# Two-layer sequence trunk: HGRN, RWKV-style, S5 and mLSTM mixers with FFN

A Trainium2 kernel in Tile, and a series of changes to it. Each change is traced through the code, then its result is given.

The kernel runs a 512-step, 1024-channel sequence through two layers of normalisation, mixers and a gated FFN; the large projections split fp32 operands into F32R high and low parts and sum three matmuls. In layer 0 the generators of the `hgrn` heads and of the `rw_*` stages are stepped in turn by `weave` and `beside` as `PRM['prog']` lists them, and that stepping fixes the order in which the code writes its tiles. The `rw_*` stages prepare 64-step chunks, pass 32x32 blocks through the DRAM tiles `scr_a` and `scr_u` to and from `rw_inverse` on GpSimd, and then solve and chain them with matmuls into `rtile` slots, of which there are three. `hgrn` builds `att` from a level-0 product under a mask and five levels of `V.copy_predicated`, with masks taken from `con`. Tile derives waits from the accesses to the tiles, and a tile whose tag has no free slot waits at its first write.

## The kernel

This version passes the check below. Parts that the changes do not touch are left out, as marked.

~~~python
import math
from contextlib import ExitStack
import numpy as np
import concourse.bass as bass
import concourse.tile as tile
from concourse import mybir
from concourse._compat import with_exitstack
F32 = mybir.dt.float32
F32R = mybir.dt.float32r
U32 = mybir.dt.uint32
AF = mybir.ActivationFunctionType
ALU = mybir.AluOpType
ADD, SUB, MUL, MAX, MIN = ALU.add, ALU.subtract, ALU.mult, ALU.max, ALU.min
P = 128
SEQ = 512
DM = 1024
KD = DM // P
HID = 2816
KH = HID // P
RMS_EPS = 1e-6
GN_EPS = 64e-5
HALF = (slice(0, 64), slice(64, 128))
KAPPA = math.exp(-0.5)
_PSPEC = [
# ... lines 25 to 31 left out
PCOL = {}
# ... lines 33 to 36 left out
NPAR = _n
C_ID = 0
C_M7 = 128
C_BO = C_M7 + 128 + 64
C_MST = C_BO + 128
C_I2 = C_MST + 128
NCON = C_I2 + 64
# ... lines 44 to 46 left out
def _constants():
    c = np.zeros((P, NCON), np.float32)
    c[:, C_ID:C_ID + P] = np.eye(P)
    s = np.arange(P)[:, None]
    t = np.arange(P)[None, :]
    c[:, C_M7:C_M7 + P] = (s == t) | ((s % 2 == 0) & (t == s + 1))
    for n in (32, 16, 8, 4, 2):
        m = 64 // n
        c[:, C_M7 + P + m:C_M7 + P + 2 * m] = (s // (2 * n) == t[:, :m]) & (s % (2 * n) < n)
    c[:, C_BO:C_BO + P] = s // 64 == t // 64
    tt = np.arange(64)[None, :]
    c[:, C_MST:C_MST + 64] = (s % 64) < tt
# ... lines 59 to 65 left out
def _mlstm_perm():
    p = []
    for h in range(4):
        p += list(range(h * 192, h * 192 + 128))
    for h in range(4):
        p += list(range(h * 192 + 128, h * 192 + 192))
    return np.array(p)
def _cols(w, cols):
    a = w[:, cols]
    k, n = a.shape
    a = a.reshape(k // P, P, n // P, P)
    return np.ascontiguousarray(a.transpose(2, 1, 0, 3).reshape(n // P, P, k))
def _rows(w, cols, per):
    a = w[:, cols]
    k, n = a.shape
    a = a.reshape(k // (P * per), per, P, n)
    return np.ascontiguousarray(a.transpose(0, 2, 1, 3).reshape(k // (P * per), P, per * n))
def _layout(i):
# ... lines 84 to 87 left out
    def put(name, v):
        v = v.reshape(-1, P).T
        par[:, PCOL[name]:PCOL[name] + v.shape[1]] = v
# ... lines 91 to 109 left out
    o["par"] = par
    o["con"], o["con2"] = _constants()
    we = i["w_in_even"][0]
    b0 = 2048
# ... lines 114 to 158 left out
    def gp(a):
        return a.reshape(8, 2 * 64, *a.shape[2:])
# ... lines 161 to 163 left out
    s5[:, 16:24] = np.repeat(i["c_log_step"][0].reshape(8, 2), 64, axis=1).T
    for j, n in enumerate(("c_b_re", "c_b_im")):
        s5[:, 24 + j * 128:24 + (j + 1) * 128] = gp(i[n][0]).transpose(1, 0, 2).reshape(P, 128)
    for j, n in enumerate(("c_c_re", "c_c_im")):
        a = i[n][0].transpose(0, 2, 1)
        s5[:, 280 + j * 128:280 + (j + 1) * 128] = gp(a).transpose(1, 0, 2).reshape(P, 128)
    o["s5"] = s5
    o["glu"] = _cols(i["c_glu_w"][0], np.arange(256)).transpose(1, 0, 2).reshape(P, 512).copy()
    return o
PRM = {'a': 2, 'b': 14, 'c': (0, 1, 2, 3), 'seq': ['L', 'P0', 'P1', 'H0', 'P2', 'P3', 'H1', 'H2', 'H3'], 'm': {}, 'prog': [[('F', 'P1')], [('rwp', 0, 0), ('F', 'H0')], [('inv', 0, 0), ('rwp', 0, 1)], [('inv', 0, 1), ('rwd', 0, 0), ('F', 'P3')], [('rwd', 0, 1), ('rwp', 1, 0), ('F', 'H1')], [('inv', 1, 0), ('rwp', 1, 1), ('F', 'H2')], [('inv', 1, 1), ('rwd', 1, 0), ('F', 'H3')]], 'e': 0.3, 'k': 10.0, 'hb': (0, 1, 2, 3), 'ha': (0, 1, 2, 3), 'hk': (0, 1, 2, 3), 'dq': 'gggg'}
@with_exitstack
def trunk(ctx: ExitStack, tc: tile.TileContext, A, out, dbg=None, start=0):
    nc = tc.nc
    V, S, G, T = nc.vector, nc.scalar, nc.gpsimd, nc.tensor
    PS = bass.MemoryType.PSUM
    def tap(name, ap):
        if dbg is not None and name in dbg:
            nc.sync.dma_start(dbg[name], ap)
    class Pools:
        def __init__(self):
            self.st = ExitStack()
        def pool(self, name, bufs=1, **kw):
            return self.st.enter_context(tc.tile_pool(name=name, bufs=bufs, **kw))
        def close(self):
            self.st.close()
    WP = 256
    const = ctx.enter_context(tc.tile_pool(name="const", bufs=1))
    whl = ctx.enter_context(tc.tile_pool(name="whl", bufs=2 * 1024 // WP))
    psd = ctx.enter_context(tc.tile_pool(name="psd", bufs=2, space=PS))
    ps0 = ExitStack()
    psm = [ps0.enter_context(tc.tile_pool(name="psm", bufs=3, space=PS))]
    psr = ps0.enter_context(tc.tile_pool(name="psr", bufs=3, space=PS))
    dram = ctx.enter_context(tc.tile_pool(name="dram", bufs=1, space=bass.MemoryType.DRAM))
    NOSYNC = mybir.DependencyInfo(mybir.DependencyClass.NoSync, mybir.DependencyReason.DATA)
    SETS = {AF.Exp: "natural_log_exp_and_others", AF.Ln: "natural_log_exp_and_others",
# ... lines 199 to 201 left out
    def act(o, i, f, bias=0.0, scale=1.0):
        want = SETS.get(f)
        if want is not None and want != epoch["set"]:
            ld = S.preload_act_table_set(want)
            for u in epoch["users"]:
                tc.add_manual_dep(ld.ins, u, NOSYNC, reason="table")
            epoch.update(set=want, load=ld.ins.name, users=[])
        a = S.activation(o, i, f, bias=bias, scale=scale)
        if want is not None:
            tc.add_manual_dep(a.ins, epoch["load"], NOSYNC, reason="table")
            epoch["users"].append(a.ins.name)
    def sigmoid(o, x, nbias=0.0):
        act(o, x, AF.Exp, bias=nbias, scale=-1.0)
        act(o, o, AF.Ln, bias=1.0)
        act(o, o, AF.Exp, scale=-1.0)
    def newton(r_, v, t):
        act(t, r_, AF.Square)
        V.scalar_tensor_tensor(t, v, -0.5, t, MUL, MUL)
        V.scalar_tensor_tensor(r_, t, 1.5, r_, ADD, MUL)
    def mm(o, w, a, start=True, stop=True):
        T.matmul(o, w, a, start=start, stop=stop)
    def mtile(name="m"):
        return psm[-1].tile([P, SEQ], F32, tag="m", name=name)
    def rtile(name="r"):
        return psr.tile([P, SEQ], F32, tag="r", name=name)
    def dtile():
        return psd.tile([P, SEQ], F32, tag="d", name="d")
    def bc(ap, n):
        return ap.unsqueeze(1).to_broadcast([ap.shape[0], n, ap.shape[1]])
    order = []
    if start < 1:
        for s in PRM["seq"]:
            nm, a, b = {"L": ("wB", 0, 2), "P": ("wB", 2, 3), "H": ("wA", 0, 4)}[s[0]]
            a += b * int(s[1:] or 0)
# ... lines 236 to 248 left out
    def onpool(unit, part):
        return PRM["a"] <= unit < PRM["b"] and part in PRM["c"]
    ready = []
    wlast = []
    pos = [0, 0]
    AHEAD = 1
    def wissue():
        nm, u, c0, n = order[pos[1]]
        raw = whl.tile([P, 1024], F32, tag="raw", name="raw", bufs=2)
        nc.sync.dma_start(raw[:, :n], A[nm][u][:, c0:c0 + n])
        parts = []
        last = nm == "wD1" and u == KD - 1
        if last and c0 == 0:
            wlast.extend(htiles()[:2])
        for c in range(0, n, WP):
# ... lines 264 to 266 left out
            else:
                hi = whl.tile([P, WP], F32R, tag="hi", name="hi")
                lo = whl.tile([P, WP], F32R, tag="lo", name="lo")
# ... lines 270 to 273 left out
    def wget(nm):
        assert order[pos[0]][0] == nm, (nm, order[pos[0]])
        while pos[1] <= pos[0] + AHEAD and pos[1] < len(order):
            wissue()
        pos[0] += 1
        return ready[pos[0] - 1]
    def split(h, l, src, eng=V):
        S.copy(h, src)
        eng.tensor_tensor(l, src, h.bitcast(F32), SUB)
    def mm3(ps, wh, wl, ah, al, first, last):
        mm(ps, wh, ah, first, False)
        mm(ps, wh, al, False, False)
        mm(ps, wl, ah, False, last)
    later = []
    early = [0]
    def defer(f):
        later.append(f)
        early[0] = PRM.get("d", 2)
    def flush():
        while later:
            later.pop(0)()
# ... lines 295 to 307 left out
    def run(gen, until=None):
        while True:
            try:
                if next(gen) == until and until is not None:
                    return None
            except StopIteration as e:
                return e.value
    def proj(nm, hh, hl):
        return run(projg(nm, hh, hl))
    def weave(*streams):
        live = [[0.0, j, g, m] for j, (g, m) in enumerate(streams)]
        while live:
            e = min(live, key=lambda t: t[:2])
            v = next(e[2], None)
            if v is None or v == e[3]:
                live.remove(e)
            elif not isinstance(v, str):
                e[0] += v
    def scaled(gen, f):
        for v in gen:
            yield v * f
    def beside(*gens):
        gens = list(gens)
        n = len(gens)
        while gens:
            for g in list(gens):
                v = next(g, None)
                if v is None:
                    gens.remove(g)
                else:
                    yield v / n
    class Norm:
        def __init__(self, pool, gname, hh, hl, rstd, eng):
            self.pool, self.g, self.hh, self.hl, self.rstd, self.eng = pool, gname, hh, hl, rstd, eng
            self.n = 0
        def step(self, k, x):
            pool = self.pool
            if self.hh is not None:
                act(self.hh[:, k, :], x, AF.Copy, scale=pc(self.g, k))
                V.scalar_tensor_tensor(self.hl[:, k, :], x, pc(self.g, k), self.hh[:, k, :].bitcast(F32), MUL, SUB)
            if not self.n:
                act(self.rstd, x, AF.Square)
            else:
                sq = pool.tile([P, SEQ], F32, tag="sq", name="sq", bufs=2)
                act(sq, x, AF.Square)
                self.eng.tensor_tensor(self.rstd, self.rstd, sq, ADD)
            self.n += 1
        def stats(self):
            ps = mtile()
            mm(ps, ones, self.rstd)
            v, t = (self.pool.tile([P, SEQ], F32, tag="sq", name="sq", bufs=2) for _ in range(2))
            V.tensor_scalar(v, ps, 1.0 / DM, RMS_EPS, MUL, ADD)
            act(self.rstd, v, AF.Ln)
            act(self.rstd, self.rstd, AF.Exp, scale=-0.5)
            newton(self.rstd, v, t)
    con = const.tile([P, NCON], F32, name="con")
    par = const.tile([P, NPAR], F32, name="par")
    def pc(name, j=0):
        c = PCOL[name] + j
        return par[:, c:c + 1]
    nc.sync.dma_start(par, A["par"])
    S.preload_act_table_set("natural_log_exp_and_others")
    ident = con[:, C_ID:C_ID + P]
    blk1 = con[:, C_BO:C_BO + P]
    id2 = con[:, C_I2:C_I2 + 64]
    ones = const.tile([P, P], F32, name="ones")
    V.memset(ones, 1.0)
    rst64 = const.tile([P, 256], F32, name="rst64")
    V.memset(rst64, 1.0)
    V.memset(rst64.rearrange("p (c t) -> p c t", t=64)[:, :, 0:1], 0.0)
    cb = const.tile([P, 8], F32, name="cb")
    for j, v in enumerate((RMS_EPS, GN_EPS, 10.0 * math.log(2.0), math.pi / 2)):
        V.memset(cb[:, j:j + 1], v)
    B_RMS, B_GN, B_KK, B_PI2 = (cb[:, j:j + 1] for j in range(4))
    ph = ctx.enter_context(tc.tile_pool(name="h", bufs=1, side="right"))
    def htiles():
        return (ph.tile([P, KD, SEQ], F32R, tag="hh", name="hh"), ph.tile([P, KD, SEQ], F32R, tag="hl", name="hl"),
                ph.tile([P, SEQ], F32, tag="rstd", name="rstd"))
    def xtiles(st, src):
        px = st.pool("x", side="right")
        x = [px.tile([P, SEQ], F32, name=f"x{k}") for k in range(KD)]
        for k in range(KD):
            nc.scalar.dma_start(x[k], src[k])
        return x
    def halves(f):
        for h in range(2):
            f(HALF[h], slice(64 * h, 64 * h + 64))
    scr_wt = dram.tile([P, 2, 8, P], F32, name="scr_wt")
    scr_cl = dram.tile([P, 2, 8, 9, 16], F32, name="scr_cl")
    scr_k = dram.tile([32, 8, 240], F32, name="scr_k")
    scr_lam = dram.tile([P, 2, 6, 8], F32, name="scr_lam")
    def s5_setup(p5):
        sp = p5.tile([P, 24 + 512], F32, name="sp")
        nc.sync.dma_start(sp, A["s5"])
        yield 0
        sm = p5.tile([P, 24, 8], F32, name="sm")
# ... lines 404 to 424 left out
        pwr = p5.tile([P, 8, 9], F32, name="pwr")
        pwi = p5.tile([P, 8, 9], F32, name="pwi")
# ... lines 427 to 435 left out
        ct = [p5.tile([P, 2 * 9 * 16], F32, name=f"ct{j}") for j in range(2)]
# ... lines 437 to 459 left out
        for a, n in ((1, 1), (2, 2), (4, 4)):
            shp = [P, 8, n]
            cmul(V, pwr[:, :, a + 1:a + 1 + n], pwi[:, :, a + 1:a + 1 + n],
                 pwr[:, :, 1:1 + n], pwi[:, :, 1:1 + n],
                 pwr[:, :, a:a + 1].to_broadcast(shp), pwi[:, :, a:a + 1].to_broadcast(shp), shp)
        yield 0
        lam = p5.tile([P, 2, 6, 8], F32, name="lam")
        V.tensor_copy(lam[:, 0, 0, :], pwr[:, :, 8])
        V.tensor_copy(lam[:, 1, 0, :], pwi[:, :, 8])
        for k in range(5):
            cmul(V, lam[:, 0, k + 1, :], lam[:, 1, k + 1, :], lam[:, 0, k, :], lam[:, 1, k, :],
                 lam[:, 0, k, :], lam[:, 1, k, :], [P, 8])
        nc.sync.dma_start(scr_lam, lam)
        bre, bim, cre, cim = (sp[:, 24 + 128 * j:24 + 128 * (j + 1)].rearrange("p (a h) -> p a h", h=16)
                              for j in range(4))
        bbr = p5.tile([P, 8, 16], F32, name="bbr")
        bbi = p5.tile([P, 8, 16], F32, name="bbi")
        shp = [P, 8, 16]
        cmul(V, bbr, bbi, cfr.unsqueeze(2).to_broadcast(shp), cfi.unsqueeze(2).to_broadcast(shp), bre, bim, shp)
        for b in range(4):
            q = slice(2 * b, 2 * b + 2)
            wd = p5.tile([P, 2, 2, 8, 16], F32, tag="wd", name="wd")
            cl = p5.tile([P, 2, 2, 9, 16], F32, tag="cl", name="cl")
            for o, n, m_r, m_i in ((wd, 8, bbr, bbi), (cl, 9, cre, cim)):
                yield 0
                shp = [P, 2, n, 16]
                cmul(G, o[:, 0], o[:, 1], pwr[:, q, 0:n].unsqueeze(3).to_broadcast(shp),
                     pwi[:, q, 0:n].unsqueeze(3).to_broadcast(shp), m_r[:, q].unsqueeze(2).to_broadcast(shp),
                     m_i[:, q].unsqueeze(2).to_broadcast(shp), shp)
            G.tensor_scalar(cl[:, 1], cl[:, 1], -1.0, None, MUL)
            bbd = p5.tile([P, 2, 2, 32], F32, tag="bbd", name="bbd")
# ... lines 491 to 495 left out
            kks = p5.tile([32, 2, 240], F32, tag="kks", name="kks")
            G.memset(kks[:, :, 0:112], 0.0)
            yield 0
            nc.sync.dma_start(scr_cl[:, :, q], cl)
            ps = mtile()
            for r in range(2):
# ... lines 502 to 504 left out
            wt = p5.tile([P, 2, 2, P], F32, tag="wt", name="wt")
# ... lines 506 to 512 left out
            yield 0
            nc.sync.dma_start(scr_wt[:, :, q], wt)
            nc.sync.dma_start(scr_k[:, q], kks)
    def layer0():
        hh, hl, rstd = htiles()
# ... lines 518 to 523 left out
        for k in range(KD):
            xk = px.tile([P, SEQ], F32, name=f"x{k}")
            nc.sync.dma_start(xk, A["xT"][:, k, :])
            x.append(xk)
            if k in (0, KD - 1):
                wissue()
        nc.sync.dma_start(con, A["con"])
        lora = pu.tile([P, 1024], F32, name="lora")
        nc.sync.dma_start(lora, A["lora"])
        for k in range(KD):
            nrm.step(k, x[k])
        defer(nrm.stats)
        lbt = pu.tile([P, 8, 4], F32, name="lbt")
        t0, t1, t2 = (par[:, PCOL[f"lb{j}"]:PCOL[f"lb{j}"] + 4] for j in range(3))
        V.tensor_tensor(lbt[:, 0, :], t0, t1, MAX)
        V.tensor_tensor(lbt[:, 0, :], lbt[:, 0, :], t2, MAX)
        for j, l in enumerate((t0, t1, t2)):
            V.tensor_tensor(lbt[:, 1 + j, :], l, lbt[:, 0, :], SUB)
        act(lbt[:, 1:4, :], lbt[:, 1:4, :], AF.Exp)
# ... lines 543 to 547 left out
        nwa = pu.tile([P, 8], F32, name="nwa")
        V.tensor_scalar(nwa, par[:, PCOL["w0"]:PCOL["w0"] + 8], -1.0, None, MUL)
        oka = pu.tile([P, 4], F32, name="oka")
        V.tensor_scalar(oka, par[:, PCOL["ka"]:PCOL["ka"] + 4], -1.0, 1.0, MUL, ADD)
        omu = pu.tile([P, 14], F32, name="omu")
        V.tensor_scalar(omu, par[:, PCOL["mu_r"]:PCOL["mu_r"] + 14], -1.0, 1.0, MUL, ADD)
        scr_ya = dram.tile([4, P, SEQ], F32, name="scr_ya")
        scr_yb = dram.tile([2, P, SEQ], F32, name="scr_yb")
        scr_a = dram.tile([2, 2, 2, 2, 2, 4, 32, 32], F32, name="scr_a")
        scr_u = dram.tile([2, 2, 2, 2, 2, 4, 32, 32], F32, name="scr_u")
        mlev = con[:, C_M7 + P:C_M7 + P + 64].bitcast(U32)
        mst = con[:, C_MST:C_MST + 64]
        min_ = con[:, C_MST + 64:C_MST + 128]
        mboth = con[:, C_MST:C_MST + 128]
        N2 = 256
        praw = l0.pool("raw")
        sl = Pools()
        pl = sl.pool("rw")
        def ring(name):
            return pa.tile([P, SEQ], F32, tag="ring", name=name, bufs=5)
        def pair(t, n):
            v = t.rearrange("p (b h t) -> p b h t", h=2, t=n)
            return v[:, :, 0, :], v[:, :, 1, :]
        def hgrn(h):
            us = []
            for j in range(4):
                ps = yield from projg("wA", hh, hl)
                u = ring("vf") if j == 3 else pa.tile([P, SEQ], F32, tag=f"u{j}", name=f"u{j}")
# ... lines 576 to 582 left out
            vt = pa.tile([P, SEQ], F32, tag="vt", name="vt")
# ... lines 584 to 593 left out
            k = pa.tile([P, SEQ], F32, tag="k", name="k", bufs=1)
            V.tensor_scalar(k, f, -1.0, 1.0, MUL, ADD)
            act(f, f, AF.Ln)
            c = pa.tile([P, SEQ], F32, tag="c", name="c", bufs=1)
            for j in range(2):
                V.tensor_tensor_scan(c[:, j * N2:(j + 1) * N2], rst64, f[:, j * N2:(j + 1) * N2], 0.0, MUL, ADD)
            att = pa.tile([P, SEQ], F32, tag="att", name="att", bufs=1)
            a3 = att.rearrange("p (b t) -> p b t", t=P)
            e0 = ring("e0")
            e1 = ring("e1")
# ... lines 604 to 610 left out
            for l, n in enumerate((1, 32, 16, 8, 4, 2)):
                pp = mtile()
                if n > 1:
                    e = ring("e")
                    ea, eb = pair(e, n)
                    ca, cb_ = pair(c, n)
                    mid = ca[:, :, n - 1:n].to_broadcast([P, SEQ // (2 * n), n])
                    (V if h in PRM["hb"] else G).tensor_tensor(eb, cb_, mid, SUB)
                    (V if h in PRM["ha"] else G).tensor_tensor(ea, mid, ca, SUB)
                    act(e, e, AF.Exp)
                    V.tensor_tensor(eb, eb, pair(q, n)[1], MUL)
                    V.tensor_tensor(ea, ea, pair(k, n)[0], MUL)
                    m = 64 // n
                    for b in range(4):
                        mm(pp[:, b * 64:(b + 1) * 64], e[:, b * P:(b + 1) * P], eb[:, b * m:(b + 1) * m, :])
                    V.copy_predicated(att.rearrange("p (b j h t) -> p b j h t", j=m, h=2, t=n)[:, :, :, 1, :],
                                      mlev[:, m:2 * m].unsqueeze(1).unsqueeze(3).to_broadcast([P, 4, m, n]),
                                      pp[:, 0:256].rearrange("p (b j t) -> p b j t", j=m, t=n))
                else:
                    for b in range(4):
                        t = slice(b * P, (b + 1) * P)
                        mm(pp[:, t], e0[:, t], e1[:, t])
                    V.tensor_tensor(a3, pp.rearrange("p (b t) -> p b t", t=P), bc(con[:, C_M7:C_M7 + P], 4), MUL)
                yield 1.0
            c3 = c.rearrange("p (c t) -> p c t", t=64)
# ... lines 636 to 638 left out
            kd = ring("kd")
            (V if h in PRM["hk"] else G).tensor_tensor(kd.rearrange("p (c t) -> p c t", t=64), c3[:, :, 63:64].to_broadcast([P, 8, 64]), c3, SUB)
            act(kd, kd, AF.Exp)
            V.tensor_tensor(kd, kd, k, MUL)
# ... lines 643 to 654 left out
            st = pa.tile([P, 7, P], F32, tag="st", name="st")
# ... lines 656 to 661 left out
            for b in range(4):
                t = slice(b * P, (b + 1) * P)
                mm(po[:, t], vt[:, t], att[:, t], True, False)
                for i in (2 * b, 2 * b + 1):
                    if i > 0:
# ... lines 667 to 682 left out
            V.scalar_tensor_tensor(y, y, pc("a_norm", h), sg, MUL, MUL)
            nc.sync.dma_start(scr_ya[h], y)
            tap(f"ya{h}", y)
        def zeroed(name, shape):
            t = pl.tile(shape, F32, tag=name, name=name)
            G.memset(t, 0.0)
            return t
        bbs = [zeroed(f"bb{j}", [P, 4, P]) for j in range(2)]
        kbs = [zeroed(f"kb{j}", [P, 4, P]) for j in range(2)]
        aks = [zeroed(f"ak{j}", [P, 4, P]) for j in range(2)]
        ubs = [zeroed(f"ub{j}", [P, 4, P]) for j in range(2)]
        ams = [zeroed(f"amb{j}", [P, 4, P]) for j in range(1)]
        wus = [zeroed(f"wu{j}", [P, 4, 2, P]) for j in range(2)]
        sbs = [zeroed(f"sb{j}", [P, P]) for j in range(2)]
        hst = [pl.tile([P, P], F32, name=f"hs{j}") for j in range(2)]
        def rset(j):
            return dict(ar=pl.tile([P, 4, 2, 64], F32, name=f"ar{j}"),
                        pb=pl.tile([P, 4, 2, 64], F32, name=f"pb{j}"),
                        kr=pl.tile([P, 4, 2, 64], F32, name=f"kr{j}"),
                        y=pl.tile([P, 4, 2, 64], F32, name=f"y{j}"),
                        vbd=zeroed(f"vbd{j}", [P, 4, P]),
                        am=pl.tile([P, 4, 32], F32, name=f"am{j}"),
                        bon=pl.tile([P, N2], F32, name=f"bon{j}"),
                        dc=pl.tile([P, 4], F32, name=f"dc{j}"))
        sets = [rset(j) for j in range(4)]
        which = {(g, p): sets[2 * (p % 2) + g] for g in range(2) for p in range(4)}
        def c4(t):
            return t.rearrange("p (c t) -> p c t", t=64)
        def t2(name):
            return pl.tile([P, N2], F32, tag="t", name=name, bufs=PRM.get("t", 7))
        sg_t = {}
        def rw_gates(q, g):
            hs = slice(g * N2, (g + 1) * N2)
            ps, pa_ = rtile(), rtile()
            for j in range(2):
                p = 2 * q + j
                c = slice(j * N2, (j + 1) * N2)
                mm(ps[:, c], lora[96:128, p * P:(p + 1) * P], la0[96:128, hs])
                mm(pa_[:, c], lora[0:32, 512 + p * P:512 + (p + 1) * P], la1[0:32, hs])
                s = pl.tile([P, N2], F32, tag="s", name="s", bufs=2)
                a = pl.tile([P, N2], F32, tag="a", name="a", bufs=2)
                sigmoid(s, ps[:, c], nwa[:, p:p + 1])
                sigmoid(a, pa_[:, c], nwa[:, 4 + p:5 + p])
                sg_t[g, p] = (s, a)
            yield 2.0
        def dq(j):
            return {"s": nc.sync, "g": G, "a": S}[PRM["dq"][j]]
        def rw_prep(g, p):
            hs = slice(g * N2, (g + 1) * N2)
            k, r, v = (t[:, hs] for t in rkv[p])
            s, a = sg_t[g, p]
            R = which[g, p]
            ar, pb, kr, y, vbd = (R[n] for n in ("ar", "pb", "kr", "y", "vbd"))
            bb, kb, ak = bbs[p % 2], kbs[p % 2], aks[p % 2]
            c = t2("c")
            V.tensor_tensor_scan(c, rst64, s, 0.0, MUL, ADD)
            V.tensor_tensor(s, c, s, SUB)
            er, ea, ek = t2("er"), t2("ea"), t2("ek")
            act(er, c, AF.Exp, scale=-KAPPA)
            act(ea, s, AF.Exp, scale=-KAPPA)
            act(ek, c, AF.Exp, scale=KAPPA)
            V.tensor_copy(R["dc"].unsqueeze(2), c4(er)[:, :, 63:64])
            yield 2.0
            sq = c
            act(sq, k, AF.Square, scale=pc("kk", p))
            ps = rtile()
            mm(ps[:, 0:N2], blk1, sq)
            rn = t2("rn")
            V.tensor_scalar(rn, ps[:, 0:N2], 1e-24, None, MAX)
            act(sq, rn, AF.Ln, scale=float(2 ** 20))
            act(sq, sq, AF.Exp, scale=-0.5, bias=B_KK)
# ... lines 754 to 764 left out
            V.scalar_tensor_tensor(sq, r, pc("rk", p), a, MUL, MUL)
            mm(ps[:, N2:], blk1, sq)
            V.tensor_tensor(R["bon"], ps[:, N2:], v, MUL)
            yield 1.0
            ps = rtile()
# ... lines 770 to 780 left out
            for h in range(2):
                for b in range(2):
                    q = 64 * h + 32 * b
                    dq(0).dma_start(scr_a[p // 2, g, p % 2, h, b].rearrange("c s t -> s c t"),
                                      pb[q:q + 32, :, 0, 32 * b:32 * b + 32])
            V.tensor_copy(R["am"], pb[:, :, 0, 32:64])
            tx = [rtile(), rtile()]
# ... lines 788 to 805 left out
            for i in range(4):
                mm(ps[:, i * 64:(i + 1) * 64], ak[:, i, :], vc[:, i * 64:(i + 1) * 64])
            S.copy(y[:, :, 1, :], c4(ps[:, 0:N2]))
        def rw_inverse(q, g):
            iu = pl.tile([32, 32, 32], F32, tag="iu", name="iu")
            dq(1).dma_start(iu, scr_a[q, g].rearrange("p h b c s t -> (p h b c) s t"))
            G.memset(iu.rearrange("p a b -> p (a b)")[:, 0:1024:33], 1.0)
            for j in range(1, 31):
                n = 31 - j
                t3 = pl.tile([32, N2], F32, tag="ti", name="ti")[:, 0:j * n].rearrange("p (a b) -> p a b", b=n)
                G.tensor_tensor(t3, iu[:, j:j + 1, j + 1:].to_broadcast([32, j, n]),
                                iu[:, 0:j, j:j + 1].to_broadcast([32, j, n]), MUL)
                G.tensor_tensor(iu[:, 0:j, j + 1:], iu[:, 0:j, j + 1:], t3, ADD)
                yield 1.2
            dq(2).dma_start(scr_u[q, g].rearrange("p h b c s t -> (p h b c) s t"), iu)
        def rw_solve(g, p):
            R = which[g, p]
            ar, pb, y = (R[n] for n in ("ar", "pb", "y"))
            ub, am, wu = ubs[p % 2], ams[0], wus[p % 2]
            for h in range(2):
                for b in range(2):
                    q = 64 * h + 32 * b
                    dq(3).dma_start(ub[q:q + 32, :, q:q + 32], scr_u[p // 2, g, p % 2, h, b].rearrange("c s t -> s c t"))
                V.tensor_copy(am[64 * h:64 * h + 32, :, 64 * h + 32:64 * h + 64], R["am"][64 * h:64 * h + 32])
            yf = y.rearrange("p c a t -> p c (a t)")
            z = pl.tile([P, 4, P], F32, tag="z", name="z", bufs=2)
            yield 2.0
            ps = rtile()
            for i in range(4):
                mm(ps[:, i * P:(i + 1) * P], ub[:, i, :], yf[:, i, :])
            S.copy(z.rearrange("p c t -> p (c t)"), ps)
            yield 1.5
            ps = rtile()
            for i in range(4):
                mm(ps[:, i * P:(i + 1) * P], am[:, i, :], z[:, i, :])
            V.tensor_tensor(z.rearrange("p c t -> p (c t)"), yf.rearrange("p c t -> p (c t)"), ps, ADD)
            yield 1.5
            ps = rtile()
            for i in range(4):
                mm(ps[:, i * P:(i + 1) * P], ub[:, i, :], z[:, i, :])
            p4 = ps.rearrange("p (c a t) -> p c a t", a=2, t=64)
            S.copy(wu[HALF[0], :, :, 0:64], p4[HALF[0]])
            V.tensor_copy(wu[HALF[1], :, :, 64:128], p4[HALF[1]])
            yield 1.5
            ps = rtile()
            for i in range(4):
                mm(ps[:, i * P:(i + 1) * P], wu[:, i, 0, :], pb[:, i].rearrange("p a t -> p (a t)"))
            mr = ar.rearrange("p c a t -> p c (a t)")
            V.tensor_tensor(mr.rearrange("p c t -> p (c t)"), mr.rearrange("p c t -> p (c t)"), ps, ADD)
            yield 1.0
        def rw_chain(g, p):
            hs = slice(g * N2, (g + 1) * N2)
            R = which[g, p]
            ar, pb, kr, vbd, dc = (R[n] for n in ("ar", "pb", "kr", "vbd", "dc"))
            mr = ar.rearrange("p c a t -> p c (a t)")
            wu, sb, hb = wus[p % 2], sbs[p % 2], hst[p % 2]
            py_ = rtile()
            for c in range(4):
# ... lines 864 to 867 left out
                if not first:
                    mm(o, hb, mr[:, c, :], False, True)
                if not (g == 1 and c == 3):
                    S.copy(sb[HALF[0], 0:64], o[HALF[0], 0:64])
# ... lines 872 to 875 left out
                    yield 1.0
                    V.tensor_scalar(hb, pt[:, 0:P], dc[:, c:c + 1], None, MUL)
                yield 1.5
            ys, sq = (kr.rearrange("p c a t -> p (c a t)")[:, j * N2:(j + 1) * N2] for j in range(2))
            S.copy(c4(ys), py_.rearrange("p (c a t) -> p c a t", a=2, t=64)[:, :, 1, :])
            yield 1.0
            pm = rtile()
            mm(pm[:, 0:N2], blk1, ys)
            V.scalar_tensor_tensor(ys, pm[:, 0:N2], -1.0 / 64, ys, MUL, ADD)
            act(sq, ys, AF.Square)
            yield 1.5
            mm(pm[:, N2:], blk1, sq)
            v, tmp = (R["y"].rearrange("p c a t -> p (c a t)")[:, j * N2:(j + 1) * N2] for j in range(2))
            V.tensor_scalar(v, pm[:, N2:], 1.0 / 64, GN_EPS, MUL, ADD)
            act(sq, v, AF.Ln)
            act(sq, sq, AF.Exp, scale=-0.5)
# ... lines 892 to 896 left out
            pg = rtile()
            mm(pg[:, 0:N2], lora[0:96, p * P:(p + 1) * P], la0[0:96, hs])
            V.tensor_tensor(R["bon"], ys, pg[:, 0:N2], MUL)
            tap(f"yb{p}_{g}", R["bon"])
            if p < 2:
                nc.sync.dma_start(scr_yb[p][:, hs], R["bon"])
        def shifted(ps, j, dst):
            ur = pu.tile([P, SEQ + 1], F32, tag="ur", name="ur")
            V.memset(ur[:, 0:1], 0.0)
            V.tensor_tensor(ur[:, 1:], ps, rstd, MUL)
            act(dst, ur[:, 1:], AF.Copy, scale=omu[:, j:j + 1])
            V.scalar_tensor_tensor(dst, ur[:, :SEQ], pc("mu_r", j), dst, MUL, ADD)
        la0 = pu.tile([P, SEQ], F32, tag="la0", name="la0")
        la1 = pu.tile([P, SEQ], F32, tag="la1", name="la1")
        rkv = [None] * 4
        yhl = [None] * 8
        def rw_proj(p):
            rkv[p] = []
            for j, m in enumerate((4, 0, 8)):
                ps = yield from projg("wB", hh, hl)
                u = praw.tile([P, SEQ], F32, tag=f"raw{p % 2}{j}", name=f"raw{p}{j}")
                shifted(ps, m + p, u)
                rkv[p].append(u)
        def rw_lora():
            ps = yield from projg("wB", hh, hl)
            shifted(ps, 12, la0)
            act(la0[0:96], la0[0:96], AF.Sigmoid)
            act(la0[96:128], la0[96:128], AF.Tanh)
            ps = yield from projg("wB", hh, hl)
            shifted(ps, 13, la1)
        def dense():
            for s in PRM["seq"]:
                yield from {"L": rw_lora, "P": rw_proj, "H": hgrn}[s[0]](*map(int, s[1:]))
                yield s
        def rwp(q, g):
            yield from rw_gates(q, g)
            yield from beside(rw_prep(g, 2 * q), rw_prep(g, 2 * q + 1))
        def rwd(q, g):
            yield from rw_solve(g, 2 * q)
            yield from rw_solve(g, 2 * q + 1)
            yield from beside(rw_chain(g, 2 * q), rw_chain(g, 2 * q + 1))
        F = dense()
        run(F, "L")
        sx.close()
        sa = Pools()
        pa = sa.pool("hg", side="right")
        kinds = dict(rwp=rwp, rwd=rwd, inv=rw_inverse, gates=rw_gates, prep=rw_prep, solve=rw_solve, chain=rw_chain)
        def build(s):
            if s[0] == "then":
                for c in s[1:]:
                    yield from build(c)
            elif s[0] == "beside":
                yield from beside(*(build(c) for c in s[1:]))
            else:
                yield from scaled(kinds[s[0]](*s[1:]), PRM["m"].get(s[0], 1.0))
# ... lines 952 to 960 left out
        def ytile():
            pool, tag = free.pop(0)
            return pool.tile([P, SEQ], F32R, tag=tag, name="ysp")
        def outa():
            for k in (0, 1, 2, 4, 5, 3):
                yhl[k] = (ytile(), ytile())
                raw = pl.tile([P, SEQ], F32, tag=f"ak{k % 2}", name="yraw")
# ... lines 968 to 986 left out
    def ffn(l, x, hh, hl, rstd, pf, on_ready, side=()):
# ... lines 988 to 990 left out
        for n in range(KH):
            pg = proj(f"wGU{l}", hh, hl)
            g1 = pf.tile([P, SEQ], F32, tag="g1", name="g1", bufs=2)
# ... lines 994 to 998 left out
            ah.append(pf.tile([P, SEQ], F32R, name=f"ah{n}"))
            al.append(pf.tile([P, SEQ], F32R, name=f"al{n}"))
# ... lines 1001 to 1019 left out
    scr_x = dram.tile([KD, P, SEQ], F32, name="scr_x")
    if start < 1:
# ... lines 1022 to 1038 left out
        psm.append(ctx.enter_context(tc.tile_pool(name="psn", bufs=6, space=PS)))
# ... lines 1040 to 1044 left out
        def ready0(n):
            if not box:
                box.extend(htiles())
                box.append(Norm(pn, "g_mix1", *box, G))
            box[3].step(n, x[n])
            nc.scalar.dma_start(scr_x[n], x[n])
            tap(f"x2_{n}", x[n])
# ... lines 1052 to 1068 left out
    scr_c = dram.tile([2, 8, 16, 8, 64], F32, name="scr_c")
    scr_y = dram.tile([16, 16, 8, 64], F32, name="scr_y")
    ALL = slice(0, P)
    ROW = (64, 0, 96, 32)
    HD = 1.0 / math.sqrt(192.0)
    s1 = Pools()
    p1 = s1.pool("u1")
    yc = [p1.tile([P, SEQ], F32, name=f"yc{n}") for n in range(2)]
    smq = Pools()
    pq = smq.pool("mq")
    con2 = pq.tile([P, NCON2], F32, name="con2")
    nc.scalar.dma_start(con2, A["con2"])
    neg = con2[:, C2_NEG:C2_NEG + P]
    vt1 = pq.tile([P, 4, SEQ], F32, name="vt1")
    vt2 = pq.tile([P, 4, 4, P], F32, name="vt2")
# ... lines 1084 to 1086 left out
    qt = [pq.tile([P, SEQ], F32, tag=f"qt{n}", name=f"qt{n}") for n in range(6)]
    ka = [pq.tile([P, SEQ], F32, tag=f"ka{n}", name=f"ka{n}") for n in range(4)]
    kb_ = [pq.tile([P, SEQ], F32, tag=f"kb{n}", name=f"kb{n}") for n in range(4)]
    for h in range(4):
        G.memset(kb_[h][HALF[1 - h % 2]], 0.0)
    so = [pq.tile([P, SEQ], F32, name=f"so{n}") for n in range(6)]
    emx = pq.tile([P, SEQ], F32, name="emx")
    nmx = pq.tile([P, SEQ], F32, name="nmx")
    agc = pq.tile([P, 40], F32, name="agc")
    gates_u = []
    def conv(ps, name, n, dst, urgent):
        ur = pcv.tile([P, SEQ + 3], F32, tag="ur", name="ur", bufs=2)
        V.memset(ur[:, 0:3], 0.0)
        V.tensor_tensor(ur[:, 3:], ps, rstd, MUL)
        t = pcv.tile([P, SEQ], F32, tag="ct", name="ct", bufs=2)
# ... lines 1102 to 1107 left out
        else:
            sg = pcv.tile([P, SEQ], F32, tag="cs", name="cs")
# ... lines 1110 to 1112 left out
    def qk(g):
        for n in (2 * g, 4 + g, 2 * g + 1):
            ps = yield from projg("wQ", hh, hl)
            conv(ps, "cq", n, [(ALL, qt[n])], g == 0)
            ps = yield from projg("wK", hh, hl)
            if n < 4:
                dst = [(ALL, ka[n])]
            else:
                dst = [(HALF[j], kb_[2 * (n - 4) + j]) for j in range(2)]
            conv(ps, "ck", n, dst, g == 0)
    def ogate(g):
        for n in (2 * g, 4 + g, 2 * g + 1):
            ps = yield from projg("wS", hh, hl)
            V.tensor_tensor(so[n], ps, rstd, MUL)
            if g == 0:
                act(so[n], so[n], AF.Tanh, scale=0.5)
                V.tensor_scalar(so[n], so[n], 0.5, 0.5, MUL, ADD)
            else:
                sigmoid(so[n], so[n])
    def values():
        for n in range(6):
            ps = yield from projg("wV", hh, hl)
            vf = pcv.tile([P, SEQ], F32, tag="ct", name="vf", bufs=2)
# ... lines 1136 to 1147 left out
    def dense1():
# ... lines 1149 to 1152 left out
        gt = prow.tile([36, SEQ], F32, name="gt")
# ... lines 1154 to 1163 left out
    def s5():
        for n in range(2):
            ur = p5.tile([P, 8, 64], F32, tag="ur", name="ur")
# ... lines 1167 to 1169 left out
        lam = p5.tile([P, 2, 6, 8], F32, name="lam")
        wt = p5.tile([P, 2, 8, P], F32, name="wt")
        cl = p5.tile([P, 2, 8, 9, 16], F32, name="cl")
        tz = p5.tile([P, 8, 2, P], F32, name="tz")
        glu = p5.tile([P, SEQ], F32, name="glu")
# ... lines 1175 to 1179 left out
        ub5 = p5.tile([P, 16, 64], F32, name="ub5")
# ... lines 1181 to 1183 left out
        hst5 = p5.tile([P, 2, 8, 65], F32, name="hst5")
# ... lines 1185 to 1192 left out
        yg = p5.tile([P, 16, 64], F32, name="yg")
# ... lines 1194 to 1199 left out
        ks = [p5.tile([P, 8, 64], F32, name=f"ks{j}") for j in range(3)]
        ks.append(p5.tile([P, 8, 64], F32, tag="ur", name="ks3"))
# ... lines 1202 to 1231 left out
        for n in range(2):
            ys = p5.tile([P, 8, 64], F32, tag="ur", name="ys5")
# ... lines 1234 to 1255 left out
    hglu = p1.tile([P, 2], F32, name="hglu")
    V.tensor_scalar(hglu, par[:, PCOL["glu_b"]:PCOL["glu_b"] + 2], 0.5, None, MUL)
    AGI = {}
    def gates():
        gt = gates_u[0]
        V.tensor_scalar(gt, gt, par[0:36, PCOL["gate_b"]:PCOL["gate_b"] + 1], None, ADD)
        fr = prow.tile([4, SEQ], F32, name="fr")
        V.tensor_copy(fr, gt[32:36])
        ir = gt[0:4]
        ra, rb_, rc, ml, fc = (prow.tile([4, SEQ], F32, name=f"r{j}") for j in range(5))
# ... lines 1266 to 1280 left out
        ag = prow.tile([4, 10, P], F32, name="ag")
        V.tensor_tensor(rb_, ir, fc, SUB)
        me = prow.tile([4, 4], F32, name="me")
# ... lines 1284 to 1312 left out
    def attention(g):
        na = {}
        nb = pat.tile([P, SEQ], F32, tag="nb", name="nb")
        for h in (2 * g, 2 * g + 1):
# ... lines 1317 to 1321 left out
            for j in range(4):
# ... lines 1323 to 1326 left out
                w = pat.tile([P, n], F32, tag=f"w{j}", name="w", bufs=2)
# ... lines 1328 to 1338 left out
            na[h] = pat.tile([P, SEQ], F32, tag="na", name="na", bufs=2)
# ... lines 1340 to 1348 left out
        rd = pat.tile([P, SEQ], F32, tag="rd", name="rd")
# ... lines 1350 to 1359 left out
        sqb = pat.tile([P, SEQ], F32, tag="sqb", name="sqb")
        act(sqb, nb, AF.Square)
        for h in (2 * g, 2 * g + 1):
            rw = HALF[h % 2]
            sqa = pat.tile([P, SEQ], F32, tag="sqa", name="sqa", bufs=2)
# ... lines 1365 to 1369 left out
            rs = pat.tile([P, SEQ], F32, tag="rs", name="rs", bufs=2)
            v = pat.tile([P, SEQ], F32, tag="v", name="v")
# ... lines 1372 to 1381 left out
        for n, t in ((2 * g, na[2 * g]), (2 * g + 1, na[2 * g + 1]), (4 + g, nb)):
            tap(f"yd{n}", t)
            h_, l_ = (pq.tile([P, SEQ], F32R, tag=free.pop(0), name="ysp") for _ in range(2))
# ... lines 1385 to 1391 left out
    F = dense1()
# ... lines 1393 to 1406 left out
    dt = pat.tile([P, SEQ], F32, name="dt")
# ... lines 1408 to 1412 left out
    LO, HI = (0, 1, 2, 3, 6), (4, 5, 7)
    def outa1():
        yield from F
        for n in range(2):
            h_ = pyc.tile([P, SEQ], F32R, name=f"ych{n}")
            l_ = pyc.tile([P, SEQ], F32R, name=f"ycl{n}")
# ... lines 1419 to 1448 left out
    ssq = pn.tile([P, SEQ], F32, name="ssq")
    def final(n, t=None):
        if t is None:
            sq = ssq if n == 0 else pn.tile([P, SEQ], F32, tag="sq", name="sq", bufs=2)
# ... lines 1453 to 1458 left out
        sq, r_, v = (pn.tile([P, 256], F32, tag=f"f{j}", name="f", bufs=2) for j in range(3))
# ... lines 1460 to 1479 left out
INS = ["xT", "par", "con", "con2", "wA", "wB", "lora", "wO0a", "wO0b", "wGU0", "wD0", "wGU1", "wD1",
       "wC", "wQ", "wK", "wV", "wS", "wG", "wO1a", "wO1b", "s5", "glu"]
def kernel(**inputs):
# ... lines 1483 to 1486 left out
    A = {}
    arrays = {}
    for n in INS:
        a = np.ascontiguousarray(lay[n])
        arrays[f"in_{n}_dram"] = a
        A[n] = nc.dram_tensor(f"in_{n}_dram", a.shape, mybir.dt.from_np(a.dtype), kind="ExternalInput").ap()
    out = nc.dram_tensor("out_0_dram", (KD, P, SEQ), F32, kind="ExternalOutput").ap()
# ... lines 1494 to 1499 left out
~~~

## The check

Each version is built for the chip and then run in the instruction-level simulator with its race detector on. The run must end, and the outputs must be finite and agree with the reference within bounds. A version can fail by a data race (a PSUM bank conflict among them), a semaphore race, a deadlock, NaN or inf, wrong values, a read of memory that it has not written, or a refusal by the build. The simulator fills memory that was never written with NaN and refuses most reads of bytes that still belong to an earlier tile. Tile gives a tile its slot at its first write; tiles of one tag take their slots in the order in which the code first writes them, while other ready work may be reordered; a deadlock over slots is found when the kernel is built.

## Change 1, to the kernel above

~~~diff
--- before.py
+++ after.py
@@ -37,7 +37,7 @@
 NPAR = _n
 C_ID = 0
 C_M7 = 128
-C_BO = C_M7 + 128 + 64
+C_BO = C_M7 + 6 * 128
 C_MST = C_BO + 128
 C_I2 = C_MST + 128
 NCON = C_I2 + 64
@@ -170,7 +170,7 @@
     o["s5"] = s5
     o["glu"] = _cols(i["c_glu_w"][0], np.arange(256)).transpose(1, 0, 2).reshape(P, 512).copy()
     return o
-PRM = {'a': 2, 'b': 14, 'c': (0, 1, 2, 3), 'seq': ['L', 'P0', 'P1', 'H0', 'P2', 'P3', 'H1', 'H2', 'H3'], 'm': {}, 'prog': [[('F', 'P1')], [('rwp', 0, 0), ('F', 'H0')], [('inv', 0, 0), ('rwp', 0, 1)], [('inv', 0, 1), ('rwd', 0, 0), ('F', 'P3')], [('rwd', 0, 1), ('rwp', 1, 0), ('F', 'H1')], [('inv', 1, 0), ('rwp', 1, 1), ('F', 'H2')], [('inv', 1, 1), ('rwd', 1, 0), ('F', 'H3')]], 'e': 0.3, 'k': 10.0, 'hb': (0, 1, 2, 3), 'ha': (0, 1, 2, 3), 'hk': (0, 1, 2, 3), 'dq': 'gggg'}
+PRM = {'a': 2, 'b': 14, 'c': (0, 1, 2, 3), 'seq': ['L', 'P0', 'P1', 'H0', 'P2', 'P3', 'H1', 'H2', 'H3'], 'm': {}, 'prog': [[('F', 'P1')], [('rwp', 0, 0), ('F', 'H0')], [('inv', 0, 0), ('rwp', 0, 1)], [('inv', 0, 1), ('rwd', 0, 0), ('F', 'P3')], [('rwd', 0, 1), ('rwp', 1, 0), ('F', 'H1')], [('inv', 1, 0), ('rwp', 1, 1), ('F', 'H2')], [('inv', 1, 1), ('rwd', 1, 0), ('F', 'H3')]], 'e': 0.3, 'k': 10.0, 'hb': (0, 1, 2, 3), 'ha': (0, 1, 2, 3), 'hk': (0, 1, 2, 3)}
 @with_exitstack
 def trunk(ctx: ExitStack, tc: tile.TileContext, A, out, dbg=None, start=0):
     nc = tc.nc
@@ -372,7 +372,7 @@
     id2 = con[:, C_I2:C_I2 + 64]
     ones = const.tile([P, P], F32, name="ones")
     V.memset(ones, 1.0)
-    rst64 = const.tile([P, 256], F32, name="rst64")
+    rst64 = const.tile([P, SEQ], F32, name="rst64")
     V.memset(rst64, 1.0)
     V.memset(rst64.rearrange("p (c t) -> p c t", t=64)[:, :, 0:1], 0.0)
     cb = const.tile([P, 8], F32, name="cb")
@@ -555,7 +555,7 @@
         scr_yb = dram.tile([2, P, SEQ], F32, name="scr_yb")
         scr_a = dram.tile([2, 2, 2, 2, 2, 4, 32, 32], F32, name="scr_a")
         scr_u = dram.tile([2, 2, 2, 2, 2, 4, 32, 32], F32, name="scr_u")
-        mlev = con[:, C_M7 + P:C_M7 + P + 64].bitcast(U32)
+        M7 = con[:, C_M7:C_M7 + 6 * P].bitcast(U32).rearrange("p (l t) -> p l t", t=P)
         mst = con[:, C_MST:C_MST + 64]
         min_ = con[:, C_MST + 64:C_MST + 128]
         mboth = con[:, C_MST:C_MST + 128]
@@ -595,8 +595,7 @@
             V.tensor_scalar(k, f, -1.0, 1.0, MUL, ADD)
             act(f, f, AF.Ln)
             c = pa.tile([P, SEQ], F32, tag="c", name="c", bufs=1)
-            for j in range(2):
-                V.tensor_tensor_scan(c[:, j * N2:(j + 1) * N2], rst64, f[:, j * N2:(j + 1) * N2], 0.0, MUL, ADD)
+            V.tensor_tensor_scan(c, rst64, f, 0.0, MUL, ADD)
             att = pa.tile([P, SEQ], F32, tag="att", name="att", bufs=1)
             a3 = att.rearrange("p (b t) -> p b t", t=P)
             e0 = ring("e0")
@@ -623,8 +622,8 @@
                     m = 64 // n
                     for b in range(4):
                         mm(pp[:, b * 64:(b + 1) * 64], e[:, b * P:(b + 1) * P], eb[:, b * m:(b + 1) * m, :])
-                    V.copy_predicated(att.rearrange("p (b j h t) -> p b j h t", j=m, h=2, t=n)[:, :, :, 1, :],
-                                      mlev[:, m:2 * m].unsqueeze(1).unsqueeze(3).to_broadcast([P, 4, m, n]),
+                    o, u = (a.rearrange("p (b j h t) -> p b j h t", j=m, h=2, t=n)[:, :, :, 1, :] for a in (att, M7[:, l, :]))
+                    V.copy_predicated(o, u.to_broadcast([P, 4, m, n]),
                                       pp[:, 0:256].rearrange("p (b j t) -> p b j t", j=m, t=n))
                 else:
                     for b in range(4):
@@ -725,8 +724,6 @@
                 sigmoid(a, pa_[:, c], nwa[:, 4 + p:5 + p])
                 sg_t[g, p] = (s, a)
             yield 2.0
-        def dq(j):
-            return {"s": nc.sync, "g": G, "a": S}[PRM["dq"][j]]
         def rw_prep(g, p):
             hs = slice(g * N2, (g + 1) * N2)
             k, r, v = (t[:, hs] for t in rkv[p])
@@ -735,7 +732,7 @@
             ar, pb, kr, y, vbd = (R[n] for n in ("ar", "pb", "kr", "y", "vbd"))
             bb, kb, ak = bbs[p % 2], kbs[p % 2], aks[p % 2]
             c = t2("c")
-            V.tensor_tensor_scan(c, rst64, s, 0.0, MUL, ADD)
+            V.tensor_tensor_scan(c, rst64[:, 0:N2], s, 0.0, MUL, ADD)
             V.tensor_tensor(s, c, s, SUB)
             er, ea, ek = t2("er"), t2("ea"), t2("ek")
             act(er, c, AF.Exp, scale=-KAPPA)
@@ -781,7 +778,7 @@
             for h in range(2):
                 for b in range(2):
                     q = 64 * h + 32 * b
-                    dq(0).dma_start(scr_a[p // 2, g, p % 2, h, b].rearrange("c s t -> s c t"),
+                    nc.sync.dma_start(scr_a[p // 2, g, p % 2, h, b].rearrange("c s t -> s c t"),
                                       pb[q:q + 32, :, 0, 32 * b:32 * b + 32])
             V.tensor_copy(R["am"], pb[:, :, 0, 32:64])
             tx = [rtile(), rtile()]
@@ -808,7 +805,7 @@
             S.copy(y[:, :, 1, :], c4(ps[:, 0:N2]))
         def rw_inverse(q, g):
             iu = pl.tile([32, 32, 32], F32, tag="iu", name="iu")
-            dq(1).dma_start(iu, scr_a[q, g].rearrange("p h b c s t -> (p h b c) s t"))
+            nc.sync.dma_start(iu, scr_a[q, g].rearrange("p h b c s t -> (p h b c) s t"))
             G.memset(iu.rearrange("p a b -> p (a b)")[:, 0:1024:33], 1.0)
             for j in range(1, 31):
                 n = 31 - j
@@ -817,7 +814,7 @@
                                 iu[:, 0:j, j:j + 1].to_broadcast([32, j, n]), MUL)
                 G.tensor_tensor(iu[:, 0:j, j + 1:], iu[:, 0:j, j + 1:], t3, ADD)
                 yield 1.2
-            dq(2).dma_start(scr_u[q, g].rearrange("p h b c s t -> (p h b c) s t"), iu)
+            nc.sync.dma_start(scr_u[q, g].rearrange("p h b c s t -> (p h b c) s t"), iu)
         def rw_solve(g, p):
             R = which[g, p]
             ar, pb, y = (R[n] for n in ("ar", "pb", "y"))
@@ -825,10 +822,10 @@
             for h in range(2):
                 for b in range(2):
                     q = 64 * h + 32 * b
-                    dq(3).dma_start(ub[q:q + 32, :, q:q + 32], scr_u[p // 2, g, p % 2, h, b].rearrange("c s t -> s c t"))
+                    nc.sync.dma_start(ub[q:q + 32, :, q:q + 32], scr_u[p // 2, g, p % 2, h, b].rearrange("c s t -> s c t"))
                 V.tensor_copy(am[64 * h:64 * h + 32, :, 64 * h + 32:64 * h + 64], R["am"][64 * h:64 * h + 32])
             yf = y.rearrange("p c a t -> p c (a t)")
-            z = pl.tile([P, 4, P], F32, tag="z", name="z", bufs=2)
+            z = pl.tile([P, 4, P], F32, tag="z", name="z")
             yield 2.0
             ps = rtile()
             for i in range(4):
~~~

The change gives each `hgrn` level a full 128-column mask slice of `con` through `M7`, runs one scan over `SEQ`, issues the `scr_a` and `scr_u` transfers from `nc.sync`, and leaves `z` one buffer. Two things are to be checked: whether `_constants` fills the columns that `M7[:, l, :]` reads with each level's mask, and whether successive `rw_solve` calls can share one `z` slot.

The loop in `_constants` is untouched: for n = 32, 16, 8, 4, 2 it stores m = 64 // n columns at `C_M7 + P + m`, so the five masks lie packed in columns 2 to 63 of slice 1 of `M7`. For l = 1, n = 32, `hgrn` now reads that slice at its h = 1 columns, 32 to 63 and 96 to 127. Columns 32 to 63 are the packed n = 2 mask, which tests `s // 4` against the column minus 32.

Take s = 0, t = 33. The stored test compares 0 with 1, so the predicate is 0 and level n = 32 copies nothing there. Column 33 is an h = 0 column for n = 16, 8, 4 and 2, so no other level writes it, and level 0 had multiplied it by a zero of its own mask. Key 0 loses its weight for query 33.

The last reads of `z` are the third matmul group of `rw_solve`. `rwd` exhausts `rw_solve(g, 2 * q)` before it starts the next, so one slot serves. The matmul of `vt` with the damaged `att` carries wrong sums to the output.

Verdict: it gives wrong values.

Result: the version gave wrong values.

~~~text
output 0 (1, 512, 1024): relative error 6.901e-01 (under 2e-2 is asked for); farthest at (0, 93, 755): -37.359375 for 61.68728256225586
~~~

## Change 2, to the kernel above

~~~diff
--- before.py
+++ after.py
@@ -735,7 +735,7 @@
             ar, pb, kr, y, vbd = (R[n] for n in ("ar", "pb", "kr", "y", "vbd"))
             bb, kb, ak = bbs[p % 2], kbs[p % 2], aks[p % 2]
             c = t2("c")
-            V.tensor_tensor_scan(c, rst64, s, 0.0, MUL, ADD)
+            V.tensor_tensor_scan(c, rst64[:, 0:N2], s, 0.0, MUL, ADD)
             V.tensor_tensor(s, c, s, SUB)
             er, ea, ek = t2("er"), t2("ea"), t2("ek")
             act(er, c, AF.Exp, scale=-KAPPA)
@@ -828,7 +828,7 @@
                     dq(3).dma_start(ub[q:q + 32, :, q:q + 32], scr_u[p // 2, g, p % 2, h, b].rearrange("c s t -> s c t"))
                 V.tensor_copy(am[64 * h:64 * h + 32, :, 64 * h + 32:64 * h + 64], R["am"][64 * h:64 * h + 32])
             yf = y.rearrange("p c a t -> p c (a t)")
-            z = pl.tile([P, 4, P], F32, tag="z", name="z", bufs=2)
+            z = pl.tile([P, 4, P], F32, tag="z", name="z")
             yield 2.0
             ps = rtile()
             for i in range(4):
~~~

The change passes `rst64[:, 0:N2]` instead of `rst64` to the scan in `rw_prep` and drops `bufs=2` from the tile `z` in `rw_solve`. Two things are to be checked: whether the slice of `rst64` has the shape and the 64-column resets that the scan of `s` needs, and whether every read of one `z` can finish before the next `rw_solve` first writes its own.

`rst64` is a `[P, 256]` tile and `N2` is 256, so `rst64[:, 0:N2]` names the whole tile. It was set to 1.0 and then to 0.0 at the first column of each 64, which is columns 0, 64, 128 and 192. `s` and `c` are `[P, N2]`, so the scan has one multiplier per element and its sum restarts at each of the four chunks.

Without `bufs=2`, `z` takes the one slot that pool `rw` gives a tag. A `z` is first written by `S.copy`, read by the four `am` matmuls, rewritten by `V.tensor_tensor`, and last read by the four matmuls of the third group. `rwd` runs `rw_solve(g, 2 * q)` to its end by `yield from` before it enters the second, and no list of `PRM['prog']` names two `rwd`.

Every access of one `z`, and every `rtile` those accesses need, is therefore written in the code before the next solve's `S.copy`. That copy waits only on earlier work, which can finish without it. The slot is released, and no live `z` is overwritten.

Verdict: it passes the check.

Result: the version passed the check.

## Change 3, to the kernel above

~~~diff
--- before.py
+++ after.py
@@ -170,7 +170,7 @@
     o["s5"] = s5
     o["glu"] = _cols(i["c_glu_w"][0], np.arange(256)).transpose(1, 0, 2).reshape(P, 512).copy()
     return o
-PRM = {'a': 2, 'b': 14, 'c': (0, 1, 2, 3), 'seq': ['L', 'P0', 'P1', 'H0', 'P2', 'P3', 'H1', 'H2', 'H3'], 'm': {}, 'prog': [[('F', 'P1')], [('rwp', 0, 0), ('F', 'H0')], [('inv', 0, 0), ('rwp', 0, 1)], [('inv', 0, 1), ('rwd', 0, 0), ('F', 'P3')], [('rwd', 0, 1), ('rwp', 1, 0), ('F', 'H1')], [('inv', 1, 0), ('rwp', 1, 1), ('F', 'H2')], [('inv', 1, 1), ('rwd', 1, 0), ('F', 'H3')]], 'e': 0.3, 'k': 10.0, 'hb': (0, 1, 2, 3), 'ha': (0, 1, 2, 3), 'hk': (0, 1, 2, 3), 'dq': 'gggg'}
+PRM = {'a': 2, 'b': 14, 'c': (0, 1, 2, 3), 'seq': ['L', 'P0', 'P1', 'H0', 'P2', 'P3', 'H1', 'H2', 'H3'], 'm': {}, 'prog': [[('F', 'P1')], [('rwp', 0, 0), ('F', 'H0')], [('inv', 0, 0), ('rwp', 0, 1)], [('inv', 0, 1), ('then', ('beside', ('solve', 0, 0), ('solve', 0, 1)), ('beside', ('chain', 0, 0), ('chain', 0, 1))), ('F', 'P3')], [('then', ('beside', ('solve', 1, 0), ('solve', 1, 1)), ('beside', ('chain', 1, 0), ('chain', 1, 1))), ('rwp', 1, 0), ('F', 'H1')], [('inv', 1, 0), ('rwp', 1, 1), ('F', 'H2')], [('inv', 1, 1), ('then', ('beside', ('solve', 0, 2), ('solve', 0, 3)), ('beside', ('chain', 0, 2), ('chain', 0, 3))), ('F', 'H3')]], 'e': 0.3, 'k': 10.0, 'hb': (0, 1, 2, 3), 'ha': (0, 1, 2, 3), 'hk': (0, 1, 2, 3), 'dq': 'gggg'}
 @with_exitstack
 def trunk(ctx: ExitStack, tc: tile.TileContext, A, out, dbg=None, start=0):
     nc = tc.nc
~~~

The change replaces the three `rwd` entries of `PRM['prog']` with entries that step two `rw_solve` generators beside each other and then two `rw_chain` generators. Two things are to be checked: whether `ams[0]` holds each `rw_solve`'s own `R["am"]` blocks when its matmuls read it, and whether the `z` and `rtile` slots suffice for the interleaved order of first writes.

`ams` is built with `range(1)`, and every `rw_solve` takes `ams[0]`, whereas `ub` and `wu` are chosen by `p % 2`. Both `V.tensor_copy` calls into `am` stand before `yield 2.0`. They fill partitions 0 to 31, columns 32 to 63, and partitions 64 to 95, columns 96 to 127, the same places for each p.

`beside` calls `next` on each generator in turn. For the first pair the order is: p = 0 copies its `R["am"]`, p = 1 copies its own over both blocks, p = 0 writes `z`, p = 1 writes `z`, and then p = 0 runs its `am` matmuls. Those read the blocks of p = 1. Tile keeps this order, so there is no race, only the wrong operand.

`z` has two slots for two live solves. Each `rtile` in `rw_solve` is written and read between two yields, so its release needs no later step, and the slots suffice. The even p of each pair adds a wrong product into `z`, which passes through `wu` into `rw_chain` and the output.

Verdict: it gives wrong values.

Result: the version gave wrong values.

~~~text
output 0 (1, 512, 1024): relative error 9.013e-02 (under 2e-2 is asked for); farthest at (0, 457, 803): 3.0196611881256104 for 18.43849754333496
~~~

## Change 4, on top of change 2

~~~diff
--- before.py
+++ after.py
@@ -781,7 +781,7 @@
             for h in range(2):
                 for b in range(2):
                     q = 64 * h + 32 * b
-                    dq(0).dma_start(scr_a[p // 2, g, p % 2, h, b].rearrange("c s t -> s c t"),
+                    nc.sync.dma_start(scr_a[p // 2, g, p % 2, h, b].rearrange("c s t -> s c t"),
                                       pb[q:q + 32, :, 0, 32 * b:32 * b + 32])
             V.tensor_copy(R["am"], pb[:, :, 0, 32:64])
             tx = [rtile(), rtile()]
@@ -828,7 +828,7 @@
                     dq(3).dma_start(ub[q:q + 32, :, q:q + 32], scr_u[p // 2, g, p % 2, h, b].rearrange("c s t -> s c t"))
                 V.tensor_copy(am[64 * h:64 * h + 32, :, 64 * h + 32:64 * h + 64], R["am"][64 * h:64 * h + 32])
             yf = y.rearrange("p c a t -> p c (a t)")
-            z = pl.tile([P, 4, P], F32, tag="z", name="z")
+            z = pl.tile([P, 4, P], F32, tag="z", name="z", bufs=2)
             yield 2.0
             ps = rtile()
             for i in range(4):
~~~

The change issues the four stores from `pb` to `scr_a` in `rw_prep` from `nc.sync` instead of the queue chosen by `dq(0)`, and gives `z` two buffers again. Two things are to be checked: whether the load of `iu` in `rw_inverse`, still issued through `dq(1)`, waits for all the `scr_a` stores it reads, and whether `pb` stays unchanged until those stores have read it.

For one (q, g), `rw_prep` runs for two values of p and stores four blocks each, eight stores of 4 x 32 x 32 words. The load of `iu` covers `scr_a[q, g]`, 32768 words, exactly those eight. `PRM['prog']` puts each `rwp` one list ahead of its `inv`, so the stores are traced first. `scr_a` is a `dram.tile`, so Tile records the accesses and makes the load wait for each store it overlaps. The Trainium skill's page "DMA: Bandwidth & Descriptors" says that a wait for the full completion count orders two DMAs, whichever queues issue them. The stores are F32 to F32 without a cast, which that page allows from `nc.sync`.

`pb` belongs to a set that `which` shares between (g, p) and (g, p + 2). After the stores, the copy into `R["am"]` reads it, and later in the same `rw_prep` the `S.copy` of the transposed `bb` writes `pb[:, :, 0, :]`, which the stores read. The next preparation on that set is in a later list, and `pb` is a tracked tile, so that `S.copy`, like a write there, waits for the stores to complete. By then they have read it, and both buffers hold the right blocks.

Verdict: it passes the check.

Result: the version passed the check.

## Change 5, on top of change 2

~~~diff
--- before.py
+++ after.py
@@ -37,7 +37,7 @@
 NPAR = _n
 C_ID = 0
 C_M7 = 128
-C_BO = C_M7 + 128 + 64
+C_BO = C_M7 + 6 * 128
 C_MST = C_BO + 128
 C_I2 = C_MST + 128
 NCON = C_I2 + 64
@@ -50,9 +50,9 @@
     s = np.arange(P)[:, None]
     t = np.arange(P)[None, :]
     c[:, C_M7:C_M7 + P] = (s == t) | ((s % 2 == 0) & (t == s + 1))
-    for n in (32, 16, 8, 4, 2):
-        m = 64 // n
-        c[:, C_M7 + P + m:C_M7 + P + 2 * m] = (s // (2 * n) == t[:, :m]) & (s % (2 * n) < n)
+    for l, n in enumerate((32, 16, 8, 4, 2)):
+        m = (s // (2 * n) == t // (2 * n)) & (s % (2 * n) < n) & (t % (2 * n) >= n)
+        c[:, C_M7 + (l + 1) * P:C_M7 + (l + 2) * P] = m
     c[:, C_BO:C_BO + P] = s // 64 == t // 64
     tt = np.arange(64)[None, :]
     c[:, C_MST:C_MST + 64] = (s % 64) < tt
@@ -170,7 +170,7 @@
     o["s5"] = s5
     o["glu"] = _cols(i["c_glu_w"][0], np.arange(256)).transpose(1, 0, 2).reshape(P, 512).copy()
     return o
-PRM = {'a': 2, 'b': 14, 'c': (0, 1, 2, 3), 'seq': ['L', 'P0', 'P1', 'H0', 'P2', 'P3', 'H1', 'H2', 'H3'], 'm': {}, 'prog': [[('F', 'P1')], [('rwp', 0, 0), ('F', 'H0')], [('inv', 0, 0), ('rwp', 0, 1)], [('inv', 0, 1), ('rwd', 0, 0), ('F', 'P3')], [('rwd', 0, 1), ('rwp', 1, 0), ('F', 'H1')], [('inv', 1, 0), ('rwp', 1, 1), ('F', 'H2')], [('inv', 1, 1), ('rwd', 1, 0), ('F', 'H3')]], 'e': 0.3, 'k': 10.0, 'hb': (0, 1, 2, 3), 'ha': (0, 1, 2, 3), 'hk': (0, 1, 2, 3), 'dq': 'gggg'}
+PRM = {'a': 2, 'b': 14, 'c': (0, 1, 2, 3), 'seq': ['L', 'P0', 'P1', 'H0', 'P2', 'P3', 'H1', 'H2', 'H3'], 'm': {}, 'prog': [[('F', 'P1')], [('rwp', 0, 0), ('F', 'H0')], [('inv', 0, 0), ('rwp', 0, 1)], [('inv', 0, 1), ('then', ('beside', ('solve', 0, 0), ('solve', 0, 1)), ('beside', ('chain', 0, 0), ('chain', 0, 1))), ('F', 'P3')], [('then', ('beside', ('solve', 1, 0), ('solve', 1, 1)), ('beside', ('chain', 1, 0), ('chain', 1, 1))), ('rwp', 1, 0), ('F', 'H1')], [('inv', 1, 0), ('rwp', 1, 1), ('F', 'H2')], [('inv', 1, 1), ('then', ('beside', ('solve', 0, 2), ('solve', 0, 3)), ('beside', ('chain', 0, 2), ('chain', 0, 3))), ('F', 'H3')]], 'e': 0.3, 'k': 10.0, 'hb': (0, 1, 2, 3), 'ha': (0, 1, 2, 3), 'hk': (0, 1, 2, 3), 'dq': 'gggg'}
 @with_exitstack
 def trunk(ctx: ExitStack, tc: tile.TileContext, A, out, dbg=None, start=0):
     nc = tc.nc
@@ -372,7 +372,7 @@
     id2 = con[:, C_I2:C_I2 + 64]
     ones = const.tile([P, P], F32, name="ones")
     V.memset(ones, 1.0)
-    rst64 = const.tile([P, 256], F32, name="rst64")
+    rst64 = const.tile([P, SEQ], F32, name="rst64")
     V.memset(rst64, 1.0)
     V.memset(rst64.rearrange("p (c t) -> p c t", t=64)[:, :, 0:1], 0.0)
     cb = const.tile([P, 8], F32, name="cb")
@@ -555,7 +555,7 @@
         scr_yb = dram.tile([2, P, SEQ], F32, name="scr_yb")
         scr_a = dram.tile([2, 2, 2, 2, 2, 4, 32, 32], F32, name="scr_a")
         scr_u = dram.tile([2, 2, 2, 2, 2, 4, 32, 32], F32, name="scr_u")
-        mlev = con[:, C_M7 + P:C_M7 + P + 64].bitcast(U32)
+        M7 = con[:, C_M7:C_M7 + 6 * P].bitcast(U32).rearrange("p (l t) -> p l t", t=P)
         mst = con[:, C_MST:C_MST + 64]
         min_ = con[:, C_MST + 64:C_MST + 128]
         mboth = con[:, C_MST:C_MST + 128]
@@ -595,8 +595,7 @@
             V.tensor_scalar(k, f, -1.0, 1.0, MUL, ADD)
             act(f, f, AF.Ln)
             c = pa.tile([P, SEQ], F32, tag="c", name="c", bufs=1)
-            for j in range(2):
-                V.tensor_tensor_scan(c[:, j * N2:(j + 1) * N2], rst64, f[:, j * N2:(j + 1) * N2], 0.0, MUL, ADD)
+            V.tensor_tensor_scan(c, rst64, f, 0.0, MUL, ADD)
             att = pa.tile([P, SEQ], F32, tag="att", name="att", bufs=1)
             a3 = att.rearrange("p (b t) -> p b t", t=P)
             e0 = ring("e0")
@@ -623,8 +622,8 @@
                     m = 64 // n
                     for b in range(4):
                         mm(pp[:, b * 64:(b + 1) * 64], e[:, b * P:(b + 1) * P], eb[:, b * m:(b + 1) * m, :])
-                    V.copy_predicated(att.rearrange("p (b j h t) -> p b j h t", j=m, h=2, t=n)[:, :, :, 1, :],
-                                      mlev[:, m:2 * m].unsqueeze(1).unsqueeze(3).to_broadcast([P, 4, m, n]),
+                    o, u = (a.rearrange("p (b j h t) -> p b j h t", j=m, h=2, t=n)[:, :, :, 1, :] for a in (att, M7[:, l, :]))
+                    V.copy_predicated(o, u.to_broadcast([P, 4, m, n]),
                                       pp[:, 0:256].rearrange("p (b j t) -> p b j t", j=m, t=n))
                 else:
                     for b in range(4):
~~~

The change stores a full 128-column mask per `hgrn` level, scans all of `SEQ` at once, and has `PRM['prog']` step pairs of `rw_solve`, then of `rw_chain`, beside each other. Two things are to be checked: whether one `z` slot allows the interleaved first writes of `z` and `rtile` to proceed, and whether `ams[0]` holds each `rw_solve`'s own blocks when its matmuls read them.

`z` has one slot, as in the version it starts from, and `psr` has three. `beside` steps solve p = 0 and solve p = 1 alternately, so the `rtile` first writes of the pair come in the order: first group of 0, first of 1, second of 0, second of 1, third of 0.

Solve 0's `S.copy` takes the only `z` slot. Solve 1's `S.copy` needs it, and it comes free only after solve 0's last read of `z`, its third matmul group. That group first writes an `rtile` which tag order puts behind the one of solve 1's second group. Solve 1's second group multiplies `am` by solve 1's own `z`, which is not yet written. So solve 1's `z` waits for solve 0's third group, that waits for solve 1's second group, and that waits for solve 1's `z`. The circle is closed.

Both solves also copy into `ams[0]` before `yield 2.0`, so solve 0's blocks are replaced before its `am` matmuls. That would spoil values, but the slot deadlock is met first, while the kernel is built.

Verdict: it deadlocks.

Result: the version deadlocked.

~~~text
DeadlockException: Deadlock detected!
Tile yraw_4027 (needed by I-4028, InstDMACopy from kernel.py::967) is waiting for a slot of tag 'ak0' of pool 'rw' (bufs=1); all of that tag's slots are held by ak0_233.
Tile z_1559 (needed by I-1589, InstTensorCopy from kernel.py::835) is waiting for a slot of tag 'z' (without tag= or offset=, a tile's tag is its name) of pool 'rw' (bufs=1); all of that tag's slots are held by z_1527.
Tile yraw_4033 (needed by I-4034, InstDMACopy from kernel.py::967) is waiting for a slot of tag 'ak1' of pool 'rw' (bufs=1); all of that tag's slots are held by ak1_235.
Tile raw_4303 (needed by I-4304, InstDMACopy from kernel.py::258) is waiting for a slot of tag 'raw' (without tag= or offset=, a tile's tag is its name) of pool 'whl' (bufs=2); all of that tag's slots are held by raw_4136, raw_4226.
[cut]
~~~
